# A change to a kernel

A Trainium2 kernel in raw Bass. Each change is traced through the code before it is run; then its result is given, and at the end why.

## The inputs

From the reference program:

~~~python
D_MODEL = 1024
BATCH = 1
SEQ = 512
DEPTH = 2
HEAD_DIM = 64
N_HEADS = 16
D_MIX = N_HEADS * HEAD_DIM
N_HEADS_A = 8
N_KV_A = 2
WINDOW = 128
N_HEADS_B = 4
MOBA_BLOCK = 256
MOBA_TOPK = 3
N_HEADS_C = 4
C_KV_LATENT = 128
N_IDX_HEADS = 4
IDX_DIM = 64
DSA_TOPK = 256
D_FF = 2816
N_BUCKETS = 32
MAX_DISTANCE = 128
RMS_EPS = 1e-6
Q_BLOCK = 128
A_Q = N_HEADS_A * HEAD_DIM
A_KV = N_KV_A * HEAD_DIM
B_QKV = N_HEADS_B * HEAD_DIM
C_Q = N_HEADS_C * HEAD_DIM
C_QIDX = N_IDX_HEADS * IDX_DIM
COL_SIZES = (A_Q, A_KV, A_KV, B_QKV, B_QKV, B_QKV, C_Q, C_KV_LATENT, C_QIDX, IDX_DIM, N_IDX_HEADS)
D_IN = A_Q + 2 * A_KV + 3 * B_QKV + C_Q + C_KV_LATENT + C_QIDX + IDX_DIM + N_IDX_HEADS
N_A_LAYERS = DEPTH // 2
N_B_LAYERS = DEPTH - N_A_LAYERS
A_HEADS = 8
A_HEAD_DIM = D_MODEL // A_HEADS // 2
B_HEADS = 16
B_HEAD_DIM = D_MODEL // B_HEADS
CONV_WIDTH = 3
SUBLN_EPS = 1e-5
NEG_INF = -1e30
_drawn_inputs = setup_inputs
def setup_inputs(seed=0):
    out = dict(first_inputs(seed))
    for name, value in second_inputs(seed + 1).items():
        if name != "x":
            out[name + "_2"] = value
    return out
def setup_inputs(seed=0):
    import zlib
    import numpy as np
    out = dict(_drawn_inputs(seed))
    spreads = {}
    factors = {'a_lam_q1_2': 3.794, 'a_lam_k1_2': 3.22, 'b_f_2': 25.896, 'b_norm_pre_2': 6.304}
    for name, (base, spread) in spreads.items():
        noise = np.random.default_rng([zlib.crc32(name.encode()), seed]).standard_normal(out[name].shape)
        drawn = base * np.exp(spread * noise) if base else spread * noise
        out[name] = __import__('jax').numpy.asarray(drawn.astype(out[name].dtype))
    for name, factor in factors.items():
        out[name] = (out[name] * factor).astype(out[name].dtype)
    return out
~~~

## The kernel

This version passes the check below. Parts that the changes do not touch are left out, as marked.

~~~python
import math
from contextlib import ExitStack
import numpy as np
import concourse.bass as bass
from concourse import mybir
T, D, F, P = 512, 1024, 2816, 128
DEPTH, HD = 2, 64
KT, NT = D // P, T // P
FB = F // P
HALVES = 2
FH = FB // HALVES
BUCKETS, MAX_DIST, WINDOW = 32, 128, 128
D_IN, D_KVF = 2244, 2064
HA, HB, HC, HI = 8, 4, 4, 4
TOPK = T // 4
SCALE = HD ** -0.5
RMS_EPS, SUBLN_EPS = 1e-6, 1e-5
MASKED = -1e30
TAKEN = -3e38
NEAR = 2 * P
SPAN = T + P
PACK = P * NT * (NT + 1) // 2
LAMBDA_INIT = 0.8 - 0.6 * math.exp(0.0)
QA, KA, VA, QB, KB, VB, QC, CKV, QI, KI = 0, 4, 5, 6, 8, 10, 12, 14, 15, 17
W_IN_ORDER = [KI, QI, QI + 1, CKV] + list(range(CKV))
KI_COLS = D_IN - KI * P
# ... lines 27 to 31 left out
def kind(name):
    return "ffn" if name[:3] == "ffn" else name.split("_")[0]
def off(i):
    return P * i * (i + 1) // 2
TURN_GROUPS = [(0,), (1, 3), (2,)]
TURN_AT = {0: 0, 1: 0, 3: T - P, 2: 0}
SLOT_AT = {0: 0, 1: T, 3: 2 * T - P, 2: 2 * T}
# ... lines 39 to 48 left out
def program(nc, A, out, stages):
    f32, f32r = mybir.dt.float32, mybir.dt.float32r
    ALU, ACT, AX = mybir.AluOpType, mybir.ActivationFunctionType, mybir.AxisListType
    DS = bass.ds
# ... lines 53 to 66 left out
    XT_USES = KT // 2
    pre_norms = [n for n in stages if n != "final"]
    PRE = {}
    for n in pre_norms:
        PRE[n] = len(PRE)
# ... lines 72 to 108 left out
    JOB, HEAD, OUTB, VT_FIRST = {}, {}, {}, {}
# ... lines 110 to 114 left out
    PL_FIRST = {n: 16 * i for i, n in enumerate(n for n in stages if n[:3] in ("mix", "fox"))}
# ... lines 116 to 118 left out
    with ctx:
# ... lines 120 to 125 left out
        def put(name, shape, at=None, dt=f32):
            size = 4 * int(np.prod(shape[1:]))
            return nc.alloc_sbuf_tensor_at(name, shape, dt, offset=room(size) if at is None else at)
        def sem(name):
            return ctx.enter_context(nc.semaphore(name))
        xres = put("xres", [P, KT, T])
        h_hi, h_lo = (put(n, [P, KT, T], dt=f32r) for n in ("h_hi", "h_lo"))
        raw = [put(f"w_raw{i}", [P, FH, P]) for i in range(2)]
        w_hi = [put(f"w_hi{i}", [P, FH, P], dt=f32r) for i in range(2)]
        w_lo = [put(f"w_lo{i}", [P, FH, P], dt=f32r) for i in range(2)]
        bias_at = room(4 * (HA * NEAR + (HB + HC) * T))
# ... lines 137 to 140 left out
        decay_q = put("decay_q", [P, 4, T], bias_at + 4 * T, f32r)
        decay_k = put("decay_k", [P, 4, T], bias_at + 4 * 5 * T, f32r)
        big_at = room(4 * 24 * T)
        act_hi = put("act_hi", [P, FH, T], big_at, f32r)
        act_lo = put("act_lo", [P, FH, T], big_at + 4 * FH * T, f32r)
        proj = put("proj", [P, 24, T], big_at)
# ... lines 147 to 150 left out
        v_sp = put("v_sp", [P, NT, HD], val_at + 4 * 3 * T)
# ... lines 152 to 155 left out
        acc = put("acc", [P, KT, T], val_at)
        xtok, ytok = put("xtok", [P, NT, D], val_at), put("ytok", [P, NT, D], big_at)
        prob_at = room(2 * 4 * PACK)
        score_at = room(4 * PACK)
# ... lines 160 to 167 stand in the diff
        gated = put("gated", [P, T], prob_at)
        gate_r = put("gate_r", [P, T], prob_at + 8 * T)
        tap_g = put("tap_g", [P, T], prob_at + 4 * T)
        tap_v = put("tap_v", [P, T], prob_at + 8 * T)
        prod = put("prod", [P, T], prob_at + 12 * T)
        scaled_g, scaled_v = put("scaled_g", [P, T], prob_at + 16 * T), put("scaled_v", [P, T], score_at)
# ... lines 174 to 179 stand in the diff
        fgate = [put(f"fgate{i}", [P, T], prob_at + 4 * i * T) for i in range(5)]
# ... lines 181 to 186 stand in the diff
        ident, ones = put("ident", [P, P]), put("ones", [P, P])
        gain_rows, gains = put("gain_rows", [P, P], turned_at), put("gains", [P, P])
        conv_rows = [put(f"conv_rows{i}", [4 * FB, P], turned_at + 4 * P * (1 + i)) for i in range(4)]
        conv = put("conv", [P, DEPTH, 4, 2 * FB])
        onehot = [put(f"onehot{i}", [BUCKETS + 1, SPAN], bias_at + 4 * SPAN * i) for i in range(2)]
        table, table2 = put("table", [BUCKETS + 1, 16]), put("table2", [BUCKETS + 1, 8])
        brow = [put(f"brow{i}", [16, SPAN], bias_at + 4 * SPAN * (2 + i)) for i in range(3)]
# ... lines 194 to 205 left out
        nmax, psum_r, recip = (put(n, [P, 4, NT]) for n in ("nmax", "psum_r", "recip"))
# ... lines 207 to 210 left out
        brow_d = [nc.dram_tensor(f"bias_rows{i}", [8, P, SPAN], f32, kind="Internal") for i in range(3)]
        brow_one = [nc.dram_tensor(f"bias_row{i}", [8, SPAN], f32, kind="Internal") for i in range(3)]
        bank = [ctx.enter_context(nc.psum_tensor(f"bank{i}", [P, T], f32)) for i in range(8)]
        FIRST = {BASE[n] + i: bank[3 + 2 * (i // 2) + (BASE[n] + i) % 2]
                 for n in stages if n != "final" for i in range(4 if kind(n) == "conv" else 2)}
        def result(c):
            return FIRST.get(c, bank[c % 2])
        STATB, OUT = bank[2], bank[7]
        HALF = [slice(0, T // 2), slice(T // 2, T)]
        STAT_HALF = [STATB[:, HALF[0]], OUT[:, HALF[1]]]
        EARLY_HALF = [bank[3], bank[4]]
# ... lines 222 to 227 stand in the diff
        bank_free = [sem("bank_free0"), sem("bank_free1")]
        consts, x_in, x_turned = sem("consts"), sem("x_in"), sem("x_turned")
        gains_in, rows_in, gains_turned, rows_turned, rows_out = (
            sem("gains_in"), sem("rows_in"), sem("gains_turned"), sem("rows_turned"), sem("rows_out"))
        small_in = sem("small_in")
        tab_mm, tab_row, tab_dram, tab_back = sem("tab_mm"), sem("tab_row"), sem("tab_dram"), sem("tab_back")
        tab_one = sem("tab_one")
        ssq_ready, pool_step = sem("ssq_ready"), sem("pool_step")
        sq_ready, h_used = sem("sq_ready"), sem("h_used")
        tok_step, tok_spread = sem("tok_step"), sem("tok_spread")
        sum_ready, rms_ready, rstd_ready = sem("sum_ready"), sem("rms_ready"), sem("rstd_ready")
        t_ready, hhi_ready, h_ready = sem("t_ready"), sem("hhi_ready"), sem("h_ready")
        x_done = sem("x_done")
        half_done, half_taken = sem("half_done"), sem("half_taken")
        sq_first, sum_first, rms_first, rstd_first = sem("sq_first"), sem("sum_first"), sem("rms_first"), sem("rstd_first")
        t_first, x_first, hhi_first, h_first = sem("t_first"), sem("x_first"), sem("hhi_first"), sem("h_first")
        silu_ready, gate_ready, prod_ready = sem("silu_ready"), sem("gate_ready"), sem("prod_ready")
        acthi_ready, act_ready = sem("acthi_ready"), sem("act_ready")
        gelu_ready, tap_ready, conv_step, conv_done = sem("gelu_ready"), sem("tap_ready"), sem("conv_step"), sem("conv_done")
        shifted = sem("shifted")
        idxw_turned, dots_ready, rel_ready, score_ready = (sem("idxw_turned"), sem("dots_ready"), sem("rel_ready"),
                                                           sem("score_ready"))
        score_masked, pen_ready, penb_ready = sem("score_masked"), sem("pen_ready"), sem("penb_ready")
        ckvn_ready, kvup_done, kv_ready = sem("ckvn_ready"), sem("kvup_done"), sem("kv_ready")
        vt_turned, vt_ready = sem("vt_turned"), sem("vt_ready")
        s_ready, s_biased, p_ready, sink_ready = sem("s_ready"), sem("s_biased"), sem("p_ready"), sem("sink_ready")
        sinkin_ready = sem("sinkin_ready")
        pn_ready, pt_turned = sem("pn_ready"), sem("pt_turned")
        pt_even, pt_odd, pv_done = sem("pt_even"), sem("pt_odd"), sem("pv_done")
        ohi_ready, o_ready, o_sq = sem("ohi_ready"), sem("o_ready"), sem("o_sq")
        recip_ready, first_ready, pl_ready = sem("recip_ready"), sem("first_ready"), sem("pl_ready")
        sub_sum, sub_out, sub_inv = sem("sub_sum"), sem("sub_out"), sem("sub_inv")
# ... lines 260 to 265 stand in the diff
            eng.wait_ge(bank_free[c % 2], XT_USES + c // 2 + 1 + j)
        assert T // 256 == 2
        def softmax_job(stage, n):
            if stage.startswith("mix"):
                if n < HA:
                    h, lo = n, HD * (n % 2)
                    keys_of = proj[:, KA, :] if h // (HA // 2) == h % 2 else k_swap
                    return dict(q=proj[lo:lo + HD, QA + h // 2, :], k=keys_of[lo:lo + HD, :], window=True,
                                bias=lambda i, h=h: bias_win[:, h, NEAR - (P if i == 0 else NEAR):NEAR])
                if n < HA + HB:
                    h = n - HA
                    lo = HD * (h % 2)
                    return dict(q=proj[lo:lo + HD, QB + h // 2, :], k=proj[lo:lo + HD, KB + h // 2, :], window=False,
                                bias=lambda i, h=h: bias_far[:, h, T - P * (i + 1):T])
                h = n - HA - HB
                lo = HD * (h % 2)
                return dict(q=proj[lo:lo + HD, QC + h // 2, :], k=k_sp[lo:lo + HD, :], window=False, sparse=h,
                            bias=lambda i, h=h: (bias_far[:, HB + h, T - P:T] if i == 0 else
                                                 pen_bias[h % 2][:, off(i):off(i + 1)]))
            if stage == "diff":
                h, lo = n // 2, HD * (n % 2)
# ... lines 287 to 293 stand in the diff
            return first, P * (i + 1) - first
        def head_values(stage, v, b):
            if stage.startswith("mix"):
                if v < HA:
                    g = v // (HA // 2)
                    return v_win[:, b, HD * g:HD * (g + 1)]
                if v < HA + HB:
                    return v_blk[:, b, HD * (v - HA):HD * (v - HA + 1)]
                return v_sp[:, b, :]
            w = P if stage == "diff" else HD
            return v_all[:, b, w * v:w * (v + 1)]
# ... lines 305 to 310 left out
        gain_at, at = {}, 0
# ... lines 312 to 547 left out
        def _(act):
            def hi(c, j=0, also=None):
                if c >= len(UNIT):
                    return
                nk, cols = UNIT[c]
                if also is not None:
                    act.wait_ge(*also)
                if c >= 2:
                    act.wait_ge(mm_done, c - 1 + 2 * j)
                act.wait_ge(raw_full[c % 2], 16 * (c // 2 + 1) + 16 * j)
                nc.scalar.activation(w_hi[c % 2][:, 0:nk, 0:cols], raw[c % 2][:, 0:nk, 0:cols],
                                     ACT.Copy).then_inc(hi_ready, 1)
# ... lines 560 to 714 left out
            def exps(stage, n):
# ... lines 716 to 720 left out
                for i in range(NT):
                    w = keys(job, i)[1]
                    act.wait_ge(s_biased, NT * g + i + 1)
                    nc.scalar.activation(ring[n % len(ring)][:, off(i):off(i) + w], biased[:, off(i):off(i) + w], ACT.Exp,
                                         bias=nmax[:, g % 4, i:i + 1], scale=-1.0,
                                         accum_out=psum_r[:, g % 4, i:i + 1]).then_inc(p_ready, 1)
# ... lines 727 to 729 left out
            def probs_out(stage, v):
                g = HEAD[stage] + v
                for n, group in enumerate(TURN_GROUPS):
# ... lines 733 to 736 left out
                    act.wait_ge(pt_turned, len(TURN_GROUPS) * g + n + 1)
                    if g:
                        act.wait_ge(pv_done, g)
                    if n == 1:
                        if stage == "diff":
                            nc.scalar.activation(probs_t[:, T:2 * T], TURN[1][:, :], ACT.Copy).then_inc(pt_odd, 1)
                            continue
                        nc.scalar.activation(probs_t[:, T:T + w], TURN[1][:, 0:w], ACT.Copy)
                        nc.scalar.activation(probs_t[:, 2 * T - P:2 * T], TURN[1][:, T - P:T], ACT.Copy).then_inc(pt_odd, 1)
                        continue
                    nc.scalar.activation(probs_t[:, SLOT_AT[b]:SLOT_AT[b] + w], TURN[n][:, 0:w],
                                         ACT.Copy).then_inc(pt_even, 1)
            def head_out(stage, v):
                g = HEAD[stage] + v
                if stage == "diff":
                    act.wait_ge(pv_done, g + 1)
                    nc.scalar.activation(proj[:, v, :], OUT[:, :], ACT.Copy)
                    nc.scalar.activation(proj[:, KT + v, :], OUT[:, :], ACT.Square).then_inc(o_sq, 1)
# ... lines 755 to 760 stand in the diff
                                     scale=1.0).then_inc(sub_out, 1)
            def sub_sqrt(v):
                act.wait_ge(sub_inv, v + 1)
                nc.scalar.activation(proj[:, KT + v, :], proj[:, KT + v, :], ACT.Sqrt).then_inc(sub_root, 1)
            def sub_high(v):
                act.wait_ge(sub_norm, v + 1)
                nc.scalar.activation(h_hi[:, v, :], proj[:, 2 * KT + v, :], ACT.Copy).then_inc(ohi_ready, 1)
            def attention(stage):
                n = N_HEADS[stage]
                for m in range(2 if stage == "diff" else 3):
                    exps(stage, m)
                if stage == "diff":
                    for v in range(n):
                        if v + 1 < n:
                            exps(stage, 2 * v + 2)
                            exps(stage, 2 * v + 3)
                        if v:
                            sub_mean(v - 1)
                        probs_out(stage, v)
                        if v == n - 1:
                            for u in range(n - 2):
                                sub_sqrt(u)
                        head_out(stage, v)
                    sub_mean(n - 1)
                    sub_sqrt(n - 2)
                    for u in range(n - 1):
                        sub_high(u)
                    sub_sqrt(n - 1)
                    sub_high(n - 1)
                    return
                probs_out(stage, 0)
                for v in range(n):
                    if v + 3 < n:
                        exps(stage, v + 3)
                    if v + 1 < n:
                        probs_out(stage, v + 1)
                    head_out(stage, v)
# ... lines 798 to 833 left out
            for name in stages:
# ... lines 835 to 855 left out
                elif kind(name) == "mix":
                    l = MIX[name]
                    for i, cb in enumerate(W_IN_ORDER):
# ... lines 859 to 880 left out
                        if i == 14:
# ... lines 882 to 884 left out
                            nc.scalar.activation(v_sp_t[HD:P, :], OUT[HD:P, :], ACT.Copy).then_inc(kv_ready, 1)
                    turn_values(name, [v_win[:, :, :], v_blk[:, :, 0:P], v_blk[:, :, P:2 * P], v_sp[:, :, :]])
                    attention(name)
                    down_parts(c + 18, name)
                elif kind(name) == "diff":
                    for i in range(2, 3 * KT):
                        hi(c + i + 2)
                    turn_values(name, [v_all[:, :, P * g:P * (g + 1)] for g in range(KT)])
                    attention(name)
# ... lines 894 to 900 stand in the diff
                            wait_evacuated(act, c)
                            nc.scalar.activation(z, z, ACT.Identity, bias=bf_col[FG_ROW:FG_ROW + 16, :],
                                                 scale=1.0).then_inc(fg_act, 1)
                            act.wait_ge(fg_act, 1)
                            nc.scalar.activation(e, z, ACT.Abs).then_inc(fg_act, 1)
                            act.wait_ge(fg_act, 2)
                            nc.scalar.activation(e, e, ACT.Exp, scale=-1.0).then_inc(fg_act, 1)
                        if i == 6:
                            act.wait_ge(fg_one, 1)
                            nc.scalar.activation(cq, u, ACT.Ln).then_inc(fg_act, 1)
                        if i == 2 * KT - 1:
# ... lines 912 to 918 stand in the diff
                if name in CHAINED:
                    finish(name)
            for t in range(NT):
                for a in range(2):
                    act.wait_ge(y_turned, 2 * t + a + 1)
                    nc.scalar.activation(ytok[:, t, T * a:T * (a + 1)], bank[3 + 2 * (t % 2) + a][:, :],
                                         ACT.Copy).then_inc(y_out, 1)
        @block.vector
        def _(dve):
# ... lines 928 to 934 left out
            def lo(c, j=0):
                if c >= len(UNIT):
                    return
                nk, cols = UNIT[c]
                dve.wait_ge(hi_ready, c + 1 + 2 * j)
                nc.vector.tensor_tensor(w_lo[c % 2][:, 0:nk, 0:cols], raw[c % 2][:, 0:nk, 0:cols],
                                        w_hi[c % 2][:, 0:nk, 0:cols].bitcast(f32), ALU.subtract).then_inc(lo_ready, 1)
# ... lines 942 to 1011 left out
            def divided(c, dst, j=0, rows=slice(0, P)):
                dve.wait_ge(mm_done, c + 1 + 2 * j)
                nc.vector.tensor_tensor(dst, result(c)[rows, :], rstd[rows, :], ALU.mult).then_inc(bank_free[c % 2], 1)
# ... lines 1015 to 1157 left out
                    nc.vector.tensor_tensor_reduce(biased[:, off(i):off(i) + w], SCORES[i][:, 0:w], job["bias"](i), -SCALE,
                                                   floor, ALU.add, ALU.min, nmax[:, g % 4, i:i + 1]).then_inc(s_biased, 1)
# ... lines 1160 to 1176 left out
            def later_tiles(stage, n):
                ring = PROBS[kind(stage)]
                for i in range(NT // 2, NT):
                    tile = ring[n % len(ring)][:, off(i):off(i) + keys(softmax_job(stage, n), i)[1]]
                    ins = nc.vector.tensor_scalar(tile, tile, recip[:, n % 4, i:i + 1], None, ALU.mult)
                return ins
            def difference(v):
# ... lines 1184 to 1188 left out
                chain(later_tiles("diff", 2 * v))
# ... lines 1190 to 1193 left out
                ins.then_inc(pn_ready, 1)
            def probs_out(stage, v):
                if act_turns(stage, v):
                    return
                g = HEAD[stage] + v
                w1, w3 = (turned_width(stage, v, b) for b in TURN_GROUPS[1])
                dve.wait_ge(pt_turned, len(TURN_GROUPS) * g + 2)
                if g:
                    dve.wait_ge(pv_done, g)
                assert w1 + w3 == T
                nc.vector.tensor_copy(probs_t[:, T:2 * T], TURN[1][:, :]).then_inc(pt_odd, 1)
            def head_out(stage, v):
                if stage != "diff" and v % 2:
# ... lines 1207 to 1212 stand in the diff
            def sub_normalise(v):
                dve.wait_ge(sub_root, v + 1)
                nc.vector.scalar_tensor_tensor(proj[:, 2 * KT + v, :], proj[:, v, :], g_sub, proj[:, KT + v, :],
                                               ALU.mult, ALU.mult).then_inc(sub_norm, 1)
            def sub_low(v):
                dve.wait_ge(ohi_ready, OUTB["diff"] + v + 1)
                nc.vector.tensor_tensor(h_lo[:, v, :], proj[:, 2 * KT + v, :], h_hi[:, v, :].bitcast(f32),
                                        ALU.subtract).then_inc(o_ready, 1)
            def attention(stage):
                n = N_HEADS[stage]
                bias_max(stage, 0)
                bias_max(stage, 1)
                invert_sums(stage, 0)
                if stage == "diff":
                    for v in range(n):
                        difference(v)
                        if v + 1 < n:
                            bias_max(stage, 2 * v + 2)
                            bias_max(stage, 2 * v + 3)
                            invert_sums(stage, v + 1)
                        probs_out(stage, v)
                        if v:
                            sub_invert(v - 1)
                    for u in range(n - 2):
                        sub_normalise(u)
                    sub_invert(n - 1)
                    sub_normalise(n - 2)
                    for u in range(n - 1):
                        sub_low(u)
                    sub_normalise(n - 1)
                    sub_low(n - 1)
                    return
                bias_max(stage, 2)
                invert_sums(stage, 1)
                probs_out(stage, 0)
                for v in range(n):
                    if v + 2 < n:
                        invert_sums(stage, v + 2)
                    if v + 3 < n:
                        bias_max(stage, v + 3)
                    if v + 1 < n:
                        probs_out(stage, v + 1)
                    head_out(stage, v)
                    if stage in MIX and v < HA:
                        topk_rounds(stage, EARLY_ROUNDS + LATE * v // HA, EARLY_ROUNDS + LATE * (v + 1) // HA)
# ... lines 1258 to 1282 left out
            for name in stages:
# ... lines 1284 to 1306 left out
                elif kind(name) == "mix":
# ... lines 1308 to 1328 left out
                    attention(name)
                    output_gemm(c + 18, "add", name)
                elif kind(name) == "diff":
                    make_lambda()
                    for i in range(3 * KT):
                        divided(c + i, proj[:, i, :])
                        if i >= 2:
                            lo(c + i + 2)
                    attention(name)
# ... lines 1338 to 1344 stand in the diff
                        else:
                            divided(c + i, proj[:, i - 1, :])
                        if i >= 2:
                            lo(c + i + 2)
                        if i == 5:
                            dve.wait_ge(fg_act, 3)
                            nc.vector.tensor_scalar(u, e, 1.0, None, ALU.add).then_inc(fg_one, 1)
# ... lines 1352 to 1359 left out
                        if i == 9:
# ... lines 1361 to 1363 left out
                            chain(nc.vector.tensor_tensor_scan(cq, u, z, 0.0, ALU.mult, ALU.add))
                        if i == 11:
                            high, low, minus_high, minus_low = (t[FG_ROW:FG_ROW + 16, :] for t in fparts)
                            chain(nc.vector.tensor_copy(high, cq))
                            chain(nc.vector.tensor_tensor(low, cq, high.bitcast(f32), ALU.subtract))
                            chain(nc.vector.tensor_scalar(minus_high, high.bitcast(f32), -1.0, None, ALU.mult))
                            nc.vector.tensor_scalar(minus_low, low.bitcast(f32), -1.0, None, ALU.mult).then_inc(fg_ready, 1)
# ... lines 1371 to 1377 stand in the diff
                if name in CHAINED:
                    post(name, "sum" if kind(name) == "conv" else "set")
        @block.tensor
        def _(pe):
            def gemm(c, x_hi, x_lo, ready, count, j=0, release=False):
                b = c % 2
                nk, cols = UNIT[c]
                pe.wait_ge(lo_ready, c + 1 + 2 * j)
                if c - 2 not in FIRST:
                    pe.wait_ge(bank_free[b], XT_USES + c // 2 + j)
                for k in range(nk):
                    pe.wait_ge(ready, count + k + 1)
                    for n, (w, x) in enumerate(((w_hi, x_hi), (w_hi, x_lo), (w_lo, x_hi))):
                        mm = nc.tensor.matmul(result(c)[0:cols, :], w[b][:, k, 0:cols], x[:, k, :],
                                              start=(k == 0 and n == 0), stop=(k == nk - 1 and n == 2))
# ... lines 1393 to 1398 stand in the diff
                    pe.wait_ge(bank_free[(c + s) % 2], XT_USES + (c + s) // 2)
                for k in range(KT):
                    pe.wait_ge(h_ready, count + k + 1)
                    for s in range(2):
                        b = (c + s) % 2
                        cols = UNIT[c + s][1]
                        for n, (w, x) in enumerate(((w_hi, h_hi), (w_hi, h_lo), (w_lo, h_hi))):
                            mm = nc.tensor.matmul(result(c + s)[0:cols, :], w[b][:, k, 0:cols], x[:, k, :],
                                                  start=(k == 0 and n == 0), stop=(k == KT - 1 and n == 2))
                        if k == KT - 1:
                            mm.then_inc(mm_done, 1)
            def gemm_two(c, x_hi, x_lo, ready, count):
                nk = UNIT[c][0]
                for s, blocks in ((0, range(nk - 1)), (1, range(nk // 2)), (0, [nk - 1]), (1, range(nk // 2, nk))):
                    u = c + s
                    if blocks[0] == 0:
                        pe.wait_ge(lo_ready, u + 1)
                        pe.wait_ge(bank_free[u % 2], XT_USES + u // 2)
                    for k in blocks:
                        pe.wait_ge(ready, count + k + 1)
                        for n, (w, x) in enumerate(((w_hi, x_hi), (w_hi, x_lo), (w_lo, x_hi))):
                            mm = nc.tensor.matmul(result(u)[:, :], w[u % 2][:, k, :], x[:, k, :],
# ... lines 1421 to 1500 left out
            def gemm_pairs(c, n, x_hi, x_lo, ready, count, first=0):
                with pe.Fori(first, n // 2) as j:
                    for s in range(2):
                        gemm(c + 2 * first + s, x_hi, x_lo, ready, count, j - first if first else j)
# ... lines 1505 to 1543 left out
            def turn(stage, v):
# ... lines 1545 to 1555 left out
                for bank_t, blocks in zip(TURN, TURN_GROUPS):
                    for b in blocks:
                        last = min(b + 1, NT - 1) if job["window"] else NT - 1
                        for i in range(b, last + 1):
                            col, to = off(i) + P * b - keys(job, i)[0], TURN_AT[b] + P * (i - b)
                            mm = nc.tensor.transpose(bank_t[:, to:to + P], src[:, col:col + P], ident[:, :])
                    mm.then_inc(pt_turned, 1)
            def values(stage, v):
                g = HEAD[stage] + v
                window = softmax_job(stage, 2 * v if stage == "diff" else v)["window"]
# ... lines 1566 to 1569 left out
                elif v % 2 == 0 and v:
                    pe.wait_ge(o_ready, OUTB[stage] + v // 2)
                pe.wait_ge(pt_even, 2 * g + 2)
                pe.wait_ge(pt_odd, g + 1)
                for b in range(NT):
                    at = SLOT_AT[b]
                    if window:
                        cols = slice(P * b, P * (b + 1))
                        if b:
                            before = SLOT_AT[b - 1] + P
                            nc.tensor.matmul(OUT[rows, cols], head_values(stage, v, b - 1), probs_t[:, before:before + P],
                                             start=True, stop=False)
                        mm = nc.tensor.matmul(OUT[rows, cols], head_values(stage, v, b), probs_t[:, at:at + P],
                                              start=(b == 0), stop=True)
                    else:
# ... lines 1585 to 1590 stand in the diff
                    scores(stage, m)
                if stage == "diff":
                    for v in range(n):
                        if v + 1 < n:
                            scores(stage, 2 * v + 2)
                            scores(stage, 2 * v + 3)
                        if v:
                            sub_sums(v - 1)
                        turn(stage, v)
                        values(stage, v)
                    sub_sums(n - 1)
                    return
                turn(stage, 0)
                for v in range(n):
                    if v + 3 < n:
                        scores(stage, v + 3)
                    if v + 1 < n:
                        turn(stage, v + 1)
                    values(stage, v)
            pe.wait_ge(consts, 1)
            pe.wait_ge(x_in, 16)
            for k in range(KT):
                if k >= 2:
                    pe.wait_ge(bank_free[k % 2], k // 2)
                for t in range(NT):
                    mm = nc.tensor.transpose(bank[k % 2][:, P * t:P * (t + 1)], xtok[:, t, P * k:P * (k + 1)], ident[:, :])
# ... lines 1617 to 1634 left out
            for name in stages:
# ... lines 1636 to 1660 left out
                elif kind(name) == "mix":
                    l = MIX[name]
                    first_units(name, c, h0)
                    for i in range(2, 8):
# ... lines 1665 to 1673 left out
                        if 3 <= i <= 5:
# ... lines 1675 to 1678 left out
                            for h in range(HI):
                                r = HD * (h % 2)
                                mm = nc.tensor.matmul(DOTS[h][:, 0:w], proj[r:r + HD, QI + h // 2, P * t:P * (t + 1)],
# ... lines 1682 to 1701 left out
                elif kind(name) == "diff":
# ... lines 1703 to 1708 left out
                    turn_values(name, [(proj[:, 2 * KT + g, :], P, slice(0, P)) for g in range(KT)])
                    attention(name)
                    finish(name, h_hi, h_lo, o_ready, OUTB[name])
                elif kind(name) == "fox":
                    first_units(name, c, h0)
                    gemm(c + 2, h_hi, h_lo, h_ready, h0)
# ... lines 1715 to 1726 stand in the diff
                    if t >= 2:
                        pe.wait_ge(y_out, 2 * (t - 2) + a + 1)
                    for k in range(4 * a, 4 * a + 4):
# ... lines 1730 to 1733 left out
                        mm = nc.tensor.transpose(bank[3 + 2 * (t % 2) + a][:, P * (k % 4):P * (k % 4 + 1)],
                                                 xres[:, k, P * t:P * (t + 1)], ident[:, :])
                    mm.then_inc(y_turned, 1)
# ... lines 1737 to 1756 left out
~~~

## The check

Each version is built for the chip and then run in the instruction-level simulator with its race detector on. The run must end, and the outputs must be finite and agree with the reference within bounds. A version can fail by a data race, a semaphore race, a deadlock, NaN or inf, wrong values, a read of memory that it has not written, or a refusal by the build. The simulator fills memory that was never written with NaN and refuses most reads of bytes that still belong to an earlier tile. The race detector takes semaphore waits and drains, with what follows from them, as order. Queue order serves between TensorE's matmuls and transposes, except in the row-tile case below; on another engine it does not order a compute instruction's write after an earlier compute instruction's read, whatever the distance. It also counts as data races, when nothing orders them, two engines on one PSUM bank and 32-partition quadrant, reads included; two matmuls from different row tiles of one tiling mode into one bank and quadrant; and two Pool instructions in which different Q7 cores both read or both write the same 16 partitions, the cores being counted from each operand's start partition. A wait on an engine's compute instruction covers its earlier compute instructions. Most reads of SBUF or PSUM bytes last written under another tensor's name are refused, padding included.

## Change 1, to the kernel above

~~~diff
--- before.py
+++ after.py
@@ -160,8 +160,7 @@
         pair = [put("probs0", [P, PACK], prob_at), put("probs1", [P, PACK], prob_at + 4 * PACK)]
         third = put("probs2", [P, PACK], score_at)
         in_proj = put("probs2_mix", [P, PACK], big_at + 4 * CKV * T)
-        PROBS = {"mix": pair + [in_proj], "fox": pair + [third],
-                 "diff": pair + [third, put("probs3", [P, PACK], bias_at)]}
+        PROBS = {"mix": pair + [in_proj], "diff": pair + [third, put("probs3", [P, PACK], bias_at)]}
         rel = put("rel", [P, HI, T], prob_at)
         score = put("score", [P, PACK], score_at)
         ckv_n = put("ckv_n", [P, T], prob_at + 4 * HI * T)
@@ -174,6 +173,8 @@
         norm_t = [put(f"norm_t{i}", [P, T], prob_at + 4 * i * T) for i in range(4)]
         biased_at = room(4 * PACK)
         biased = put("biased", [P, PACK], biased_at)
+        biased2 = put("biased2", [P, PACK], bias_at + 4 * 9 * T)
+        fourth = put("probs3_fox", [P, PACK], big_at + 4 * 19 * T)
         sq = [put(f"sq{i}", [P, T], biased_at + 4 * i * T) for i in range(2)]
         sq_last = [sq[1], put("sq_last", [P, T], prob_at + 16 * T)]
         psq = put("psq", [P, T], biased_at)
@@ -181,6 +182,9 @@
         fparts = [put(f"fparts{i}", [P, T], prob_at + 4 * at * T, f32r) for i, at in enumerate((0, 1, 2, 4))]
         turned_at = room(4 * PACK)
         probs_t = put("probs_t", [P, PACK], turned_at)
+        probs_t2 = put("probs_t2", [P, PACK], big_at + 4 * 19 * T + 4 * PACK)
+        PROBS["fox"] = pair + [third, fourth]
+        BIASED2, PROBS_T2 = [biased, biased2], [probs_t, probs_t2]
         rstd2 = put("rstd2", [P, T], turned_at)
         v_sp_t = put("v_sp_t", [P, T], big_at + 4 * 23 * T)
         ssq, rms, rstd = put("ssq", [P, T]), put("rms", [P, T]), put("rstd", [P, T])
@@ -222,6 +226,12 @@
         SCORES = [bank[0], bank[1], bank[3], bank[4]]
         DOTS = [bank[3], bank[4], bank[5], bank[6]]
         TURN = [bank[5], bank[6], bank[2]]
+        NP, Q_RING, STASHED = KT, 3, 6
+        PHASES = [[(3, 0)], [(2, 0), (0, 3 * P)], [(1, 0)]]
+        PIECES = [(ph, x, i, at) for ph, part in enumerate(PHASES) for x in range(2) for i, at in part]
+        PIECES_BEFORE = [2 * sum(len(part) for part in PHASES[:ph]) for ph in range(len(PHASES) + 1)]
+        PAIR_S = [bank[3], bank[4]]
+        TURN_STEPS = [(x, n) for x in range(2) for n in range(len(TURN_GROUPS))]
         raw_full = [sem("raw_full0"), sem("raw_full1")]
         hi_ready, lo_ready = sem("hi_ready"), sem("lo_ready")
         mm_done = sem("mm_done")
@@ -260,6 +270,7 @@
         sub_root, sub_norm = sem("sub_root"), sem("sub_norm")
         lam_ready, fg_one, fg_ready, decay_in = sem("lam_ready"), sem("fg_one"), sem("fg_ready"), sem("decay_in")
         fg_act = sem("fg_act")
+        pair_ready, o_stashed = sem("pair_ready"), sem("o_stashed")
         y_turned, y_out, stored = sem("y_turned"), sem("y_out"), sem("stored")
         dve_step = sem("dve_step")
         def wait_evacuated(eng, c, j=0):
@@ -287,7 +298,7 @@
                 return dict(q=proj[lo:lo + HD, h, :], k=proj[lo:lo + HD, KT + h, :], window=False,
                             bias=lambda i, h=h: bias_diff[:, h, T - P * (i + 1):T])
             lo = HD * (n % 2)
-            return dict(q=proj[lo:lo + HD, 2 * KT + n // 2, :], k=proj[lo:lo + HD, n // 2, :], window=False, decay=n,
+            return dict(q=proj[lo:lo + HD, 2 * KT + n // 2 % Q_RING, :], k=proj[lo:lo + HD, n // 2, :], window=False, decay=n,
                         bias=lambda i: causal[:, T - P * (i + 1):T])
         def keys(job, i):
             first = P * max(0, i - 1) if job["window"] else 0
@@ -755,6 +766,58 @@
                 elif v % 2:
                     act.wait_ge(pv_done, g + 1)
                     nc.scalar.activation(h_hi[:, v // 2, :], OUT[:, :], ACT.Copy).then_inc(ohi_ready, 1)
+            def pair_exps(stage, p, ph):
+                ring = PROBS[kind(stage)]
+                for j, (phase, x, i, _) in enumerate(PIECES):
+                    if phase != ph:
+                        continue
+                    n = 2 * p + x
+                    g = JOB[stage] + n
+                    if n >= len(ring):
+                        act.wait_ge(pt_turned, len(TURN_GROUPS) * (HEAD[stage] + n - len(ring) + 1))
+                    w = P * (i + 1)
+                    act.wait_ge(s_biased, NT * (JOB[stage] + 2 * p) + j + 1)
+                    nc.scalar.activation(ring[n % len(ring)][:, off(i):off(i) + w], BIASED2[x][:, off(i):off(i) + w],
+                                         ACT.Exp, bias=nmax[:, g % 4, i:i + 1], scale=-1.0,
+                                         accum_out=psum_r[:, g % 4, i:i + 1]).then_inc(p_ready, 1)
+            def pair_turned(stage, p, x, n):
+                g, b = HEAD[stage] + 2 * p + x, TURN_GROUPS[n][0]
+                w = T - P * b
+                act.wait_ge(pt_turned, len(TURN_GROUPS) * g + n + 1)
+                act.wait_ge(pv_done, HEAD[stage] + 2 * p)
+                nc.scalar.activation(PROBS_T2[x][:, SLOT_AT[b]:SLOT_AT[b] + w], TURN[(len(TURN_GROUPS) * x + n) % 2][:, 0:w],
+                                     ACT.Copy).then_inc(pt_even, 1)
+            def pair_out(stage, p):
+                act.wait_ge(pv_done, HEAD[stage] + 2 * p + 2)
+                if p < STASHED:
+                    nc.scalar.activation(proj[:, KT + p, :], OUT[:, :], ACT.Copy).then_inc(o_stashed, 1)
+                else:
+                    nc.scalar.activation(h_hi[:, p, :], OUT[:, :], ACT.Copy).then_inc(ohi_ready, 1)
+            def pair_slots(stage, q0):
+                for p in range(-1, NP):
+                    nxt = p + 1 < NP
+                    if p >= 0:
+                        pair_turned(stage, p, 0, 0)
+                    if p >= 1:
+                        pair_out(stage, p - 1)
+                    if nxt:
+                        pair_exps(stage, p + 1, 0)
+                    if p + 3 <= NP + 1:
+                        hi(q0 + p + 3)
+                    if p >= 0:
+                        pair_turned(stage, p, 0, 2)
+                        pair_turned(stage, p, 1, 0)
+                    if nxt:
+                        pair_exps(stage, p + 1, 1)
+                    if p >= 0:
+                        pair_turned(stage, p, 1, 2)
+                    if nxt:
+                        pair_exps(stage, p + 1, 2)
+                    if p == STASHED:
+                        act.wait_ge(mm_done, q0 + NP)
+                        for k in range(STASHED):
+                            nc.scalar.activation(h_hi[:, k, :], proj[:, KT + k, :], ACT.Copy).then_inc(ohi_ready, 1)
+                pair_out(stage, NP - 1)
             def sub_mean(v):
                 act.wait_ge(sub_sum, v + 1)
                 nc.scalar.activation(proj[:, KT + v, :], OUT[:, :], ACT.Identity, bias=sub_eps[:, 0:1],
@@ -894,7 +957,7 @@
                     down_parts(c + 3 * KT, None, halves=True)
                 elif kind(name) == "fox":
                     z, e, u, cq, ck = (t[FG_ROW:FG_ROW + 16, :] for t in fgate)
-                    for i in range(1 + 3 * KT):
+                    for i in range(1 + 2 * KT):
                         if i >= 2:
                             hi(c + i + 2)
                         if i == 4:
@@ -912,7 +975,7 @@
                             for k in range(KT):
                                 h_high("fox_q", k)
                     turn_values(name, [v_all[:, :, P * g:P * (g + 1)] for g in range(KT)])
-                    attention(name)
+                    pair_slots(name, c + 1 + 2 * KT)
                     down_parts(c + 1 + 3 * KT, None, halves=True)
                 elif kind(name) == "conv":
                     conv_ff(name)
@@ -1207,6 +1270,60 @@
                     dve.wait_ge(ohi_ready, OUTB[stage] + v // 2 + 1)
                     nc.vector.tensor_tensor(h_lo[:, v // 2, :], OUT[:, :], h_hi[:, v // 2, :].bitcast(f32),
                                             ALU.subtract).then_inc(o_ready, 1)
+            def pair_max(stage, p, ph):
+                for j, (phase, x, i, at) in enumerate(PIECES):
+                    if phase != ph:
+                        continue
+                    n = 2 * p + x
+                    g = JOB[stage] + n
+                    job, w = softmax_job(stage, n), P * (i + 1)
+                    if p:
+                        dve.wait_ge(p_ready, NT * (JOB[stage] + 2 * (p - 1)) + j + 1)
+                    dve.wait_ge(pair_ready, 2 * len(PHASES) * p + 2 * ph + x + 1)
+                    nc.vector.tensor_tensor_reduce(BIASED2[x][:, off(i):off(i) + w], PAIR_S[x][:, at:at + w], job["bias"](i),
+                                                   -SCALE, -TAKEN, ALU.add, ALU.min,
+                                                   nmax[:, g % 4, i:i + 1]).then_inc(s_biased, 1)
+            def pair_sums(stage, p, x):
+                v = 2 * p + x
+                g = JOB[stage] + v
+                dve.wait_ge(p_ready, NT * (JOB[stage] + 2 * p) + PIECES_BEFORE[2] + x + 1)
+                nc.vector.reciprocal(recip[:, g % 4, :], psum_r[:, g % 4, :]).then_inc(recip_ready, 1)
+                dve.wait_ge(recip_ready, HEAD[stage] + v + 1)
+                later_tiles(stage, v).then_inc(pl_ready, 1)
+            def pair_turned(stage, p, x):
+                g = HEAD[stage] + 2 * p + x
+                dve.wait_ge(pt_turned, len(TURN_GROUPS) * g + 2)
+                dve.wait_ge(pv_done, HEAD[stage] + 2 * p)
+                nc.vector.tensor_copy(PROBS_T2[x][:, T:2 * T], TURN[(len(TURN_GROUPS) * x + 1) % 2][:, :]).then_inc(pt_odd, 1)
+            def pair_low(stage, p):
+                dve.wait_ge(ohi_ready, OUTB[stage] + p + 1)
+                src = proj[:, KT + p, :] if p < STASHED else OUT[:, :]
+                nc.vector.tensor_tensor(h_lo[:, p, :], src, h_hi[:, p, :].bitcast(f32), ALU.subtract).then_inc(o_ready, 1)
+            def pair_slots(stage, q0):
+                for p in range(-1, NP):
+                    nxt = p + 1 < NP
+                    if p > STASHED:
+                        pair_low(stage, p - 1)
+                    if nxt:
+                        pair_max(stage, p + 1, 0)
+                    if p >= 0:
+                        pair_turned(stage, p, 0)
+                    if p + 3 <= NP + 1:
+                        lo(q0 + p + 3)
+                    if nxt:
+                        pair_max(stage, p + 1, 1)
+                        pair_max(stage, p + 1, 2)
+                    if p >= 0:
+                        pair_turned(stage, p, 1)
+                    if nxt:
+                        for x in range(2):
+                            pair_sums(stage, p + 1, x)
+                    if p + 2 < NP:
+                        divided(q0 + p + 2, proj[:, 2 * KT + (p + 2) % Q_RING, :])
+                    if p == STASHED:
+                        for k in range(STASHED):
+                            pair_low(stage, k)
+                pair_low(stage, NP - 1)
             def sub_invert(v):
                 dve.wait_ge(sub_out, v + 1)
                 nc.vector.reciprocal(proj[:, KT + v, :], proj[:, KT + v, :]).then_inc(sub_inv, 1)
@@ -1338,7 +1455,7 @@
                     output_gemm(c + 3 * KT, "set", None, halves=True)
                 elif kind(name) == "fox":
                     z, e, u, cq, ck = (t[FG_ROW:FG_ROW + 16, :] for t in fgate)
-                    for i in range(1 + 3 * KT):
+                    for i in range(1 + 2 * KT):
                         if i == 0:
                             gates = slice(FG_ROW, FG_ROW + 16)
                             divided(c, z, 0, gates)
@@ -1371,7 +1488,8 @@
                         if i == 2 * KT - 1:
                             for k in range(KT):
                                 h_low("fox_q", k)
-                    attention(name)
+                    divided(c + 1 + 2 * KT, proj[:, 2 * KT, :])
+                    pair_slots(name, c + 1 + 2 * KT)
                     output_gemm(c + 1 + 3 * KT, "set", None, halves=True)
                 elif kind(name) == "conv":
                     conv_ff(name)
@@ -1393,6 +1511,17 @@
                     if release and k < nk - 1:
                         mm.then_inc(h_used, 1)
                 mm.then_inc(mm_done, 1)
+            def gemm_blocks(c, blocks, count):
+                if blocks[0] == 0:
+                    pe.wait_ge(lo_ready, c + 1)
+                    pe.wait_ge(bank_free[c % 2], XT_USES + c // 2)
+                for k in blocks:
+                    pe.wait_ge(h_ready, count + k + 1)
+                    for n, (w, x) in enumerate(((w_hi, h_hi), (w_hi, h_lo), (w_lo, h_hi))):
+                        mm = nc.tensor.matmul(bank[c % 2][:, :], w[c % 2][:, k, :], x[:, k, :],
+                                              start=(k == 0 and n == 0), stop=(k == KT - 1 and n == 2))
+                if blocks[-1] == KT - 1:
+                    mm.then_inc(mm_done, 1)
             def gemm_both(c, count):
                 for s in range(2):
                     pe.wait_ge(lo_ready, c + s + 1)
@@ -1585,6 +1714,87 @@
                         mm = nc.tensor.matmul(OUT[rows, P * b:T], head_values(stage, v, b), probs_t[:, at:at + T - P * b],
                                               start=(b == 0), stop=(b == NT - 1))
                 mm.then_inc(pv_done, 1)
+            def pair_scores(stage, p, ph):
+                pe.wait_ge(s_biased, NT * (JOB[stage] + 2 * p) + PIECES_BEFORE[ph])
+                part = PHASES[ph]
+                for i, at in part:
+                    w = P * (i + 1)
+                    for x in range(2):
+                        job = softmax_job(stage, 2 * p + x)
+                        mm = nc.tensor.matmul(PAIR_S[x][:, at:at + w], job["q"][:, P * i:P * (i + 1)], job["k"][:, 0:w],
+                                              start=True, stop="decay" not in job)
+                        if "decay" not in job and i == part[-1][0]:
+                            mm.then_inc(pair_ready, 1)
+                    for x in range(2):
+                        job = softmax_job(stage, 2 * p + x)
+                        if "decay" not in job:
+                            continue
+                        row, col = 32 * (job["decay"] % 4), job["decay"] // 4
+                        mm = nc.tensor.matmul(PAIR_S[x][:, at:at + w], decay_q[row:row + 4, col, P * i:P * (i + 1)],
+                                              decay_k[row:row + 4, col, 0:w], start=False, stop=True, tile_position=(row, 0))
+                        if i == part[-1][0]:
+                            mm.then_inc(pair_ready, 1)
+            def pair_turn(stage, p, x, n):
+                g = HEAD[stage] + 2 * p + x
+                ring = PROBS[kind(stage)]
+                src = ring[(2 * p + x) % len(ring)]
+                if n == 0:
+                    pe.wait_ge(pn_ready, g + 1)
+                    pe.wait_ge(pl_ready, PL_FIRST[stage] + 2 * p + x + 1)
+                even, odd = 2 * (HEAD[stage] + 2 * p), HEAD[stage] + 2 * p
+                step = len(TURN_GROUPS) * x + n
+                if step == 3:
+                    pe.wait_ge(pt_odd, odd + 1)
+                elif step >= 2:
+                    pe.wait_ge(pt_even, even + {2: 1, 4: 2, 5: 3}[step])
+                for b in TURN_GROUPS[n]:
+                    for i in range(b, NT):
+                        to = TURN_AT[b] + P * (i - b)
+                        mm = nc.tensor.transpose(TURN[step % 2][:, to:to + P], src[:, off(i) + P * b:off(i) + P * (b + 1)],
+                                                 ident[:, :])
+                mm.then_inc(pt_turned, 1)
+            def pair_values(stage, p):
+                g = HEAD[stage] + 2 * p
+                if p > STASHED:
+                    pe.wait_ge(o_ready, OUTB[stage] + p)
+                else:
+                    pe.wait_ge(o_stashed, p)
+                pe.wait_ge(pt_even, 2 * g + 4)
+                pe.wait_ge(pt_odd, g + 2)
+                for b in range(NT):
+                    at = SLOT_AT[b]
+                    for x in range(2):
+                        mm = nc.tensor.matmul(OUT[HD * x:HD * (x + 1), P * b:T], head_values(stage, 2 * p + x, b),
+                                              PROBS_T2[x][:, at:at + T - P * b], start=(b == 0), stop=(b == NT - 1))
+                        if b == NT - 1:
+                            mm.then_inc(pv_done, 1)
+            def pair_slots(stage, q0, count):
+                for p in range(-1, NP):
+                    nxt, more = p + 1 < NP, p + 2 < NP
+                    if nxt:
+                        wait_evacuated(pe, q0 + p + 1)
+                        pair_scores(stage, p + 1, 0)
+                    if p >= 0:
+                        pair_turn(stage, p, 0, 0)
+                        pair_turn(stage, p, 0, 1)
+                    if more:
+                        gemm_blocks(q0 + p + 2, range(0, 3), count)
+                    if nxt:
+                        pair_scores(stage, p + 1, 1)
+                    if p >= 0:
+                        pair_turn(stage, p, 0, 2)
+                        pair_turn(stage, p, 1, 0)
+                    if more:
+                        gemm_blocks(q0 + p + 2, range(3, 6), count)
+                    if nxt:
+                        pair_scores(stage, p + 1, 2)
+                    if p >= 0:
+                        pair_turn(stage, p, 1, 1)
+                        pair_turn(stage, p, 1, 2)
+                    if more:
+                        gemm_blocks(q0 + p + 2, range(6, KT), count)
+                    if p >= 0:
+                        pair_values(stage, p)
             def attention(stage):
                 n = N_HEADS[stage]
                 for m in range(2 if stage == "diff" else 3):
@@ -1715,12 +1925,12 @@
                     gemm(c + 3, h_hi, h_lo, h_ready, h0)
                     gemm_pairs(c + 4, 2 * KT - 4, h_hi, h_lo, h_ready, h0)
                     gemm(c + 2 * KT, h_hi, h_lo, h_ready, h0, release=True)
-                    gemm_pairs(c + 1 + 2 * KT, KT, h_hi, h_lo, h_ready, KT * PRE["fox_q"])
-                    wait_evacuated(pe, c + 3 * KT - 1)
-                    wait_evacuated(pe, c + 3 * KT)
+                    gemm(c + 1 + 2 * KT, h_hi, h_lo, h_ready, KT * PRE["fox_q"])
+                    wait_evacuated(pe, c + 2 * KT - 1)
+                    wait_evacuated(pe, c + 2 * KT)
                     turn_values(name, [(proj[:, KT + g, :], P, slice(0, P)) for g in range(KT)])
                     pe.wait_ge(decay_in, 16 * 64)
-                    attention(name)
+                    pair_slots(name, c + 1 + 2 * KT, KT * PRE["fox_q"])
                     finish(name, h_hi, h_lo, o_ready, OUTB[name])
             for t in range(NT):
                 for a in range(2):
~~~

### Trace

1. Hunks in order.
 - PROBS loses its "fox" entry. `biased2` goes at bias_at+9T words, `fourth` at big_at+19T, `probs_t2` just above it. PROBS["fox"] becomes four tiles.
 - PHASES/PIECES tables; score banks 3 and 4 (PAIR_S). Semaphores `pair_ready`, `o_stashed`.
 - The fox q operand becomes a ring of three proj blocks.
 - ACT: pair_exps, pair_turned, pair_out, pair_slots; loop cut to 1+2*KT.
 - DVE: pair_max, pair_sums, pair_turned, pair_low, pair_slots; loop cut likewise, plus one `divided`.
 - PE: gemm_blocks, pair_scores, pair_turn, pair_values, pair_slots; `gemm_pairs` over q becomes one `gemm`, and both `wait_evacuated` calls move.

2. Space. PACK = 1280 words = 2.5T. The bias room is 2048+4096 words = 12T; decay_k ends at 9T, and biased2 takes 9T to 11.5T. proj has 24 blocks: K 0-7, V 8-15, q 16-18. fourth takes 19T-21.5T and probs_t2 21.5T-24T. Nothing live in fox overlaps among the printed offsets, and no new room() is requested.

3. Written before read? fourth gets tiles at off 0,128,384,768 of widths 128..512, which is all 1280 words. probs_t2 gets 0..T (b=0, ACT), T..2T (DVE), and 2T..2.5T (b=2, width 256, ACT). Every `probs_t2[at:at+T-P*b]` read lies inside; b=3 reads SLOT_AT 896..1024, inside the DVE copy. The stash uses proj's own name.

4. Semaphore counts. PIECES runs ph0: x0 i3, x1 i3; ph1: x0 i2, x0 i0, x1 i2, x1 i0; ph2: x0 i1, x1 i1. PIECES_BEFORE = [0,2,6,8], and eight equals NT*2. pair_ready gains 2 per phase, 6 per pair, matching `2 * len(PHASES) * p + 2 * ph + x + 1`. pair_sums waits for 7 and 8; x0's pieces are j=0,2,3,6, so 7 suffices, and x1's last is j=7.

5. Do the scores accumulate correctly? In phase 1 bank 3 gets QK i=2 (start) on columns 0-383, decay without start, then QK i=0 (start) on 384-511, then its decay. The Trainium skill's PSUM page says first_mm clears bits over the whole bank but not data. The i=2 accumulation is finished by then, so it loses nothing. The increment comes at i=0, after both tiles. The next phase waits for s_biased of all earlier pieces, so no DVE read meets a PE write in banks 3 or 4.

6. Row tiles. QK uses 64-row tiles, decay a 32-row tile at 32*(n%4); within a phase a bank sees one 32-row position, since n is fixed per bank. Pair p+1's first phase waits s_biased for all of pair p. No two row tiles of one mode meet unordered in a bank.

7. Turn banks alternate 5,6 by step. Step 2 needs step 0's copy (ACT, pt_even +1); step 3 needs step 1's (DVE, pt_odd +1); step 4 needs step 2's (+2); step 5 needs step 3's (+3). These are the coded waits. ACT issues pt_even in order (0,0),(0,2),(1,0),(1,2). Pair p+1's steps 0 and 1 follow pair_values, which waits +4 and pt_odd +2. Closed.

8. Who raises `pn_ready` in fox? No new code does; PE waits g+1. The printed raise is in diff's `difference`; the two earlier tiles of fox heads are normalised in left-out lines, which no hunk touches, presumably fed by recip_ready. pair_sums raises recip_ready with the HEAD count and pl_ready. That producer cannot be checked here, so no fault is drawn from it.

9. Value matmuls: x0 and x1 groups interleave in OUT on rows 0-63 and 64-127, different quadrants, so each start clears only its own bits. Both contract over 128 rows, a single row tile. pv_done rises at b=3 for each x, and pair_out waits for both. v_all: ACT's turn_values precedes its pt_even copies, so PE's pt_even wait covers it.

10. OUT reuse. pair_values(p) for p≤6 waits o_stashed ≥ p, hence stash p-1 finished. For p=7 it waits o_ready OUTB+7: six pair_low in slot 6 plus pair_low(6) in slot 7. The reads at p=6,7 go ACT first, then DVE after ohi_ready.

11. Is h_hi overwritten while q GEMMs read it? Copies begin in slot 6 after mm_done ≥ q0+8, meaning unit q0+7, which PE runs in slot 5. h_lo follows ohi_ready. Closed.

12. Same-engine hazard: stash 5 is written by ACT in slot 6 and read by ACT at the end of that slot. Queue order alone would not serve. The stash precedes pair_turned(6,1,0), whose pt_even +3 PE awaits before step 5; step 5's pt_turned is awaited by ACT's pair_turned(6,1,2), before the copies. Ordered. Stashes 0-4 are ordered through pair_values(5) and pv_done.

13. q ring. `2 * KT + n // 2 % Q_RING` parses as 16+((n//2)%3). In slot p DVE writes block (p+2)%3, last read by pair p-1's scores; divided waits mm_done of gemm q0+p+2, later on PE than those reads. Unit q0 is divided before slot -1; q0+1 in slot -1, ahead of wait_evacuated in slot 0.

14. Weights. The loops end with hi/lo of c+2*KT+2 = q0+1; slots -1..6 issue q0+2..q0+9, and the old loop ended at c+3*KT+2 = q0+9. hi(q0+p+3) waits for unit q0+p+1, computed in slot p-1. gemm q0+p+2 needs the lo issued one slot earlier, and the bank freed by divided(q0+p) in slot p-2 (before slot 0 for the first units).

15. Deadlock, middle slot p=3. PE: scores(4,0), turns 0 and 1, gemm, scores(4,1) after DVE's pair_max(4,0), turns 2 and 3 after ACT (0,0) and DVE pair_turned(3,0), both issued early. scores(4,2) needs s_biased +6, from pair_max(4,1), whose producer is already behind PE. DVE's lo follows ACT's hi, which follows exps(4,0). Turns 4 and 5 need ACT's two copies. No cycle. Slot -1 skips the turns; in slot 7 only pair 7 and pair_low(6), pair_low(7) remain.

16. Buffer reuse. pair_max waits p_ready of the same piece one pair back, which also covers nmax of g-4. The exps wait pt_turned of head n-4, matching the four-tile ring; through PE's pn_ready and pl_ready it covers recip and psum_r. PROBS_T2 rewrites wait pv_done 2p. Pair 0 on biased2 follows diff's bias reads through s_biased, ACT's p_ready and later DVE waits.

17. Operands: DVE reads one PSUM input; ACT and DVE write SBUF; each matmul output fits a bank.

18. Nothing printed fails. The riskiest new access is ACT's reread of stash 5 in slot 6, closed by `pe.wait_ge(pt_even, even + {2: 1, 4: 2, 5: 3}[step])` and ACT's pt_turned wait. Remaining doubt lies in the left-out pn_ready producer and the turn_values banks. The forecast is a pass.

Verdict before the run: it passes the check (chance of passing: 77 in 100).

### Result

The version passed the check. It also gave the right result on a Trainium2 chip.

## Why change 1 passed

A near version read memory that it had not written, or went out of bounds:

~~~text
RuntimeError: Attempt to read data for sbuf tensor proj_66 (id: 23) accessed memory that's potentially conflicting with
  - act_lo_65 (line 128, 
~~~

From that version to this one:

~~~diff
--- before.py
+++ after.py
@@ -1773,4 +1773,5 @@
                     nxt, more = p + 1 < NP, p + 2 < NP
                     if nxt:
+                        wait_evacuated(pe, q0 + p + 1)
                         pair_scores(stage, p + 1, 0)
                     if p >= 0:
@@ -1930,5 +1931,4 @@
                     turn_values(name, [(proj[:, KT + g, :], P, slice(0, P)) for g in range(KT)])
                     pe.wait_ge(decay_in, 16 * 64)
-                    wait_evacuated(pe, c + 1 + 2 * KT)
                     pair_slots(name, c + 1 + 2 * KT, KT * PRE["fox_q"])
                     finish(name, h_hi, h_lo, o_ready, OUTB[name])
~~~

The easiest place to break is the ring of three q blocks. PE's `pair_scores(stage, p + 1, 0)` reads unit q0+p+1, which DVE writes at the end of slot p-1 with `divided`. The rule is the code's: a cross-engine read needs a wait that covers its producer, directly or through what follows from it, here `wait_evacuated(pe, q0 + p + 1)` in each slot that has a next pair. Nothing else orders phase 0. Its s_biased wait covers pair p's pieces, which DVE finishes before that `divided`, and `gemm_blocks` later in slot p waits only for unit q0+p. Phases 1 and 2 are covered through `pair_max`.

The near version waited once, for `c + 1 + 2 * KT`, which is unit q0 (block 16). In slot 0 the phase 0 scores of pair 1 could then read block 17 before `divided` wrote it. act_lo spans 11T to 22T of the big region, so block 17, 17T to 18T, still held act_lo's bytes. That fits the message's read of proj_66 against act_lo_65. The message names no instruction, so block 17 is the likely one. From pair 3 on, the same gap would expose an older q block; not run.

The trace in hindsight. The forecast was right. Step 13 decided it: it puts `divided` of q0+1 "ahead of wait_evacuated in slot 0", the line the near version lacked, though it does not show that no other wait orders phase 0, and step 18 ranks another access riskiest. False: step 1, "both `wait_evacuated` calls move"; they stay before `turn_values` with units changed to `c + 2 * KT - 1` and `c + 2 * KT`, while a new one enters `pair_slots`. Step 15, "only pair 7 and pair_low(6), pair_low(7) remain" in slot 7; `pair_out` of pair 6 runs there too. Step 8 (pn_ready), step 9 (turn_values) and step 16 (diff's bias) rest on left-out lines; the pass settles them for the simulator, and the chip run gave right results.

To carry over. When a block that was filled whole before a loop becomes a small ring refilled inside it, check that each trip's first read waits for the write of the block that it reads, since one wait before the loop covers only the first block.
